# A change to a kernel

A Trainium2 kernel in raw Bass. Each change is traced through the code before it is run; then its result is given, and at the end why.

## The inputs

From the reference program:

~~~python
D_MODEL = 1024
BATCH = 1
SEQ = 256
DEPTH = 1
HEAD_DIM = 64
MIX_WIDTH = D_MODEL
FOX_WIDTH = MIX_WIDTH // 2
SB_WIDTH = MIX_WIDTH - FOX_WIDTH
N_FOX_HEADS = FOX_WIDTH // HEAD_DIM
N_SB_HEADS = SB_WIDTH // HEAD_DIM
IN_PROJ_WIDTH = 3 * FOX_WIDTH + 3 * SB_WIDTH + N_FOX_HEADS
Q_BLOCK = 128
N_MEM = 256
N_XATTN_HEADS = 4
XATTN_HEAD_DIM = D_MODEL // N_XATTN_HEADS
N_GROUPS = 4
EXPERTS_PER_GROUP = 4
N_EXPERTS = N_GROUPS * EXPERTS_PER_GROUP
TOP_K_IN_GROUP = 2
D_FF_EXPERT = D_MODEL // 4
EPS = 1e-6
DEPTH_2 = 2
GRID_W = 64
CTX_LEN = 256
F_GROUPS = 4
F_GROUP_DIM = D_MODEL // 16
F_WIDTH = F_GROUPS * F_GROUP_DIM
M_HEADS = 4
M_HEAD_DIM = 3 * D_MODEL // 32
M_WIDTH = M_HEADS * M_HEAD_DIM
M_CHUNK = 64
K_CONV = 5
A_HEADS = 4
A_NOPE = 64
A_ROPE = 32
A_V = 3 * D_MODEL // 32
A_WIDTH = A_HEADS * A_V
Q_LORA = D_MODEL // 4
KV_LORA = D_MODEL // 8
ROPE_THETA = 10000.0
MLP_HIDDEN = 4 * D_MODEL
MIX_WIDTH_2 = F_WIDTH + M_WIDTH + A_WIDTH
_drawn_inputs = setup_inputs
def setup_inputs(seed=0):
    out = dict(first_inputs(seed))
    for name, value in second_inputs(seed + 1).items():
        if name != "x":
            out[name + "_2"] = value
    return out
def setup_inputs(seed=0):
    import zlib
    import numpy as np
    out = dict(_drawn_inputs(seed))
    spreads = {}
    factors = {'norm_fox_out': 2.827,
     'norm_sb_out': 2.868,
     'norm_xattn': 8.0,
     'norm_mem': 8.0,
     'norm_ffn': 3.016,
     'b_router_group': 64.0,
     'b_router_expert': 6.702,
     'norm_final': 2.692,
     'g_norm1_2': 8.0,
     'g_norm2_2': 4.611,
     'g_mlstm_2': 27.814,
     'g_q_norm_2': 8.0,
     'g_kv_norm_2': 8.0}
    for name, (base, spread) in spreads.items():
        noise = np.random.default_rng([zlib.crc32(name.encode()), seed]).standard_normal(out[name].shape)
        drawn = base * np.exp(spread * noise) if base else spread * noise
        out[name] = __import__('jax').numpy.asarray(drawn.astype(out[name].dtype))
    for name, factor in factors.items():
        out[name] = (out[name] * factor).astype(out[name].dtype)
    return out
~~~

## The kernel

This version passes the check below. Parts that the changes do not touch are left out, as marked.

~~~python
from contextlib import ExitStack
import numpy as np
import concourse.bass as bass
from concourse import mybir
F32 = mybir.dt.float32
F32R = mybir.dt.float32r
ALU = mybir.AluOpType
ACT = mybir.ActivationFunctionType
AX_X = mybir.AxisListType.X
P = 128
D = 1024
KT = D // P
# ... lines 13 to 28 left out
AHEAD = 3
CTX, LAT, ALL = slice(0, T), slice(T, 2 * T), slice(0, 2 * T)
# ... lines 31 to 33 left out
LAYER_PIECES = 1 + N_IN2 + N_OUT2 + N_UPDN
# ... lines 35 to 43 left out
S_L = S_MOE + N_MOE
# ... lines 45 to 114 left out
N_CROWD = 3 * EG
GROUP_PIECES = 6 * EG
CROWD_AT = N_PIECES
def unit_pieces():
    order = [("gate", 0), ("up", 0)]
    for n in range(N_UNIT):
        if n + 1 < N_UNIT:
            order += [("gate", n + 1), ("up", n + 1)]
        order.append(("down", n))
    return order
MOE_ORDER = [(0, j) for j in range(GROUP_PIECES - 1)]
GU, DN = [], []
UNIT_DOWN = [S_MOE + 4 + 3 * a for a in range(N_UNIT - 1)]
for _e in range(N_CROWD + 1):
    if _e < N_CROWD:
        GU.append(S_MOE + len(MOE_ORDER))
        MOE_ORDER += [(1 + _e // EG, 6 * (_e % EG) + _j) for _j in range(4)]
    if _e == 0:
        UNIT_DOWN.append(S_MOE + len(MOE_ORDER))
        MOE_ORDER.append((0, GROUP_PIECES - 1))
    else:
        DN.append(S_MOE + len(MOE_ORDER))
        MOE_ORDER += [(1 + (_e - 1) // EG, 6 * ((_e - 1) % EG) + 4 + _j) for _j in range(2)]
assert len(MOE_ORDER) == N_MOE
N_MOD = 48
MOD_QK = 6
MOD_FOX = range(0, 8)
MOD_OUT, MOD_XQ, MOD_XO = 1, 3, 0
# ... lines 143 to 151 stand in the diff
        MOD_ORDER += [(1, 16 + 4 * _i + 2 * _j), (1, 17 + 4 * _i + 2 * _j), (0, MOD_LATE + 2 * _i + _j)]
MOD_ORDER += [(1, t) for t in range(8)] + [(1, t) for t in range(32, 48)] + [(1, t) for t in range(8, 16)]
UNITS = [("fox", h, None) for h in range(NF)] + [("xat", h, None) for h in range(NX)]
for _l in range(NL):
    if _l == 0:
        UNITS += [(f"mctx{_l}", h, None) for h in range(MH)]
    UNITS += [(f"mlat{_l}", h, q) for h in range(MH) for q in range(TB)]
UNIT0 = {}
for _i, _u in enumerate(UNITS):
    UNIT0.setdefault(_u[0], _i)
class Jobs:
    def __init__(self):
        self.first, self.engines, self.counted = {}, [], []
    def add(self, phase, count, engine, counted=True):
        self.first[phase] = len(self.engines)
        self.engines += [engine] * count
        self.counted += [counted] * count
    def number(self, phase, j=0):
        return self.first[phase] + j
    def full(self, n):
        return self.counted[: n + 1].count(True)
    def emptied(self, n):
        engine = self.engines[n]
        if engine.startswith("mlstm"):
            return "ml_sum", MH * (int(engine[-1]) + 1)
        return f"job_emptied_{engine}", self.engines[: n + 1].count(engine)
JOBS = Jobs()
for _phase, _count, _engine in [("qk", 8, "act"), ("v", 4, "act"), ("xkv", 8, "act"), ("out1", 4, "dve"),
# ... lines 180 to 191 left out
def build(nc, w_stream, mod_stream, c_rows, ml_dram, table_in, small_in, x_in, mem_in, ctx_in, out):
    with ExitStack() as stack:
        sems = {}
        def S(name):
            if name not in sems:
                sems[name] = stack.enter_context(nc.semaphore(name))
            return sems[name]
        base = (nc.sbuf_base + 31) // 32 * 32
        top = [0]
        def at(name, shape, off, dtype=F32):
            n = int(np.prod(shape[1:]))
            return nc.alloc_sbuf_tensor_at(name, list(shape), dtype, offset=base + 4 * off)
# ... lines 204 to 236 left out
        w0 = take(16464)
        assert base + 4 * top[0] <= nc.sbuf_top, (base + 4 * top[0], nc.sbuf_top)
# ... lines 239 to 274 left out
        mo = at("mo", [MD, MH, 512], w0 + 9808)
        va = at("va", [P, 4, 384], w0 + 11856)
        yfh = at("yfh", [P, 2, 512], w0 + 11856, F32R)
        pf = at("pf", [P, 2, 512], w0 + 13392)
        yf = pf
        yfl = at("yfl", [P, 2, 512], w0 + 13392, F32R)
        cq = at("cq", [P, 2, 512], w0 + 14416)
        ckv = at("ckv", [P, 512], w0 + 15440)
        kr = at("kr", [MD, 512], w0 + 15952)
        ya = at("ya", [MD, MH, 512], w0 + 14416)
        hh = at("hh", [P, MC, 512], w0, F32R)
        hl = at("hl", [P, MC, 512], w0 + 8192, F32R)
        rt = small[:, 96:224].rearrange("p (b c) -> p b c", b=TB)
        emax = small[:, 96:128].rearrange("p (d q h) -> p d q h", d=2, q=4)
        hden = small[:, 128:136].rearrange("p (d q) -> p d q", d=2)
        hvar = small[:, 136:140]
        hroot = small[:, 140:144]
        gsum, gcomb, eps2 = small[:, 232:240], small[:, 240:248], small[:, 248:249]
        prob = [sq[:, i, :] for i in range(2)]
        probT = [sq[:, 2 + i, :] for i in range(2)]
        fa = sq[:, 0:2, :].rearrange("p a (b c) -> p a b c", b=TB)
        rows = [rows_buf[32 * d:32 * d + MH] for d in range(2)]
        pair = [stack.enter_context(nc.psum_tensor(f"pair{i}", [P, 1024], F32)) for i in range(4)]
        bank = [pair[i // 2][:, 512 * (i % 2):512 * (i % 2) + 512] for i in range(8)]
        uh_f32 = at("uh_f32", [P, KT, 2 * T], uh_at)
        late_slot = [at("mod_w0", [P, 1024], lw_at), at("mod_w1", [P, 1024], sq_at + 2048)]
        late_c = at("mod_c", [P, 2, 1024], rows_at + 512)
        mod_w = [[uh_f32[:, 4 * k:4 * k + 4, CTX] for k in range(2)], [late_slot[k][:, :] for k in range(2)]]
        mod_c = [[uv[:, 4 * k:4 * k + 4, CTX] for k in range(2)], [late_c[:, k, :] for k in range(2)]]
# ... lines 304 to 312 stand in the diff
                return qk_w[g % 2], qk_c
            return (fox_w[g % 2], fox_c) if g < MOD_QK + len(MOD_FOX) else (mod_w[0][g % 2], mod_c[0])
        def tab(name, rows=P):
            a, n = COL[name]
            return table[0:rows, a:a + n]
        def ltab(name):
            a, n = LCOL[name]
            return lw[:, a:a + n]
        ident, ones = tab("ident"), tab("ones")
        row_ident = [ident[32 * d:32 * d + MH, 32 * d:32 * d + MH] for d in range(2)]
        m_ge = tab("m_ge").rearrange("p (k t) -> p k t", k=2)
        rt_bank = bank[JOBS.number("moe_y", 3) % 4]
        gate_banks = [bank[6], bank[JOBS.number("moe_y", 2) % 4]]
        turn_banks = [bank[JOBS.number("moe_y", 0) % 4], bank[JOBS.number("moe_y", 1) % 4], bank[6], bank[7]]
        rt_count, rt_rank, rt_root = rt_bank[:, 336:340], rt_bank[:, 340:348], rt_bank[:, 348:350]
        slot_of, slot_sums = bank[7][:, 0:T], bank[7][:, T:T + 24]
        slots = route[:, 64:82].rearrange("p (g c) -> p g c", g=3)
        tok_v = route[:, 48:60].rearrange("p (b c) -> p b c", b=TB)
        dest = route[:, 44:46].rearrange("p (b c) -> p b c", b=TB)
        lead_w = route[:, 32:40].rearrange("p (b c) -> p b c", b=TB)
        def tok_major(x, b, f):
            c = T + f % 2 * P
            return x[:, 4 * b + f // 2, c:c + P]
        def tok_chunk(x, c):
            return x[:, 2 * c:2 * c + 2, LAT]
        def crowd(g):
            return slice((g - 1) * P, g * P)
        TRI = [(0, 0), (1, 1), (0, 1)]
        def tri(c):
# ... lines 342 to 351 left out
        class Chain:
# ... lines 353 to 360 left out
            def end(self, turns):
                assert self.n - self.start == self.per, (self.n - self.start, self.per)
# ... lines 363 to 376 left out
        def ml_pair(l, h):
            return pair[mlb(l, 2 * (h % 2)) // 2][:, :].rearrange("p (d t) -> p d t", d=2)
# ... lines 379 to 438 left out
        def _(pool):
# ... lines 440 to 444 left out
            def load_c(dst):
                for k in range(2):
                    src = c_all[:, k * 1024:(k + 1) * 1024].to_broadcast([P, 1024])
                    if len(dst[k].shape) == 3:
                        src = src.rearrange("p (a b) -> p a b", a=4)
                    pool.dma_start(dst[k], src).then_inc(S("mod_c_in"), 16)
            def load_w(dst, g, first):
                if g >= first + 2:
                    pool.wait_ge(S("mod_used"), g - 1)
                src = mod_stream[g]
                if len(dst.shape) == 3:
                    src = src.rearrange("p (a b) -> p a b", a=4)
                pool.dma_start(dst, src).then_inc(S(f"mod_in{g % 2}"), 16)
            load_c(qk_c)
            for g in range(MOD_QK):
                load_w(qk_w[g % 2], g, 0)
            pool.wait_ge(S("u_v"), normed("mem")[1])
            pool.dma_start(res[:, :, CTX], ctx_in).then_inc(S("ctx_in"), 16)
            pool.wait_ge(S("job_full"), JOBS.full(JOBS.number("v", 3)))
            load_c(fox_c)
            for g in range(MOD_QK, MOD_QK + len(MOD_FOX)):
                load_w(fox_w[g % 2], g, 0)
            pool.wait_ge(S("job_full"), JOBS.full(JOBS.number("xkv", 7)))
            load_c(mod_c[0])
            for g in range(MOD_QK + len(MOD_FOX), MOD_IN):
                load_w(mod_w[0][g % 2], g, 0)
            pool.wait_ge(S("crowd_y_lo"), 3)
            load_w(in_w[1], MOD_IN + 1, MOD_IN)
# ... lines 473 to 482 stand in the diff
                    pool.wait_ge(S("ml_e"), 8)
                cols = lin_cols(l)
                pool.dma_start(rb(l, h, k, cols), ml_dram[l, :, h, cols].rearrange("(o d) t -> o d t", o=1)
                               .to_broadcast([P, 2, cols.stop - cols.start])).then_inc(S(f"rb_in{h}_{k}"), 16)
            for l in range(NL):
                cols = lin_cols(l)
                for d in range(2):
                    pool.wait_ge(S("ml_rows"), 2 * l + d + 1)
                    pool.dma_start(ml_dram[l, d], rows[d][:, 3, :]).then_inc(S("rows_out"), 16)
                pool.wait_ge(S("rows_out"), 32 * (l + 1))
                pool.wait_ge(S("gcol_full"), 2 * l + 2)
                for k in range(2):
                    row_load(l, 2, k)
                pool.wait_ge(S("job_full"), JOBS.full(JOBS.number(f"va_{l}", 3)))
                row_load(l, 0, 0)
                if l:
                    row_load(l, 3, 0)
                pool.wait_ge(S("sm_s"), UNIT0["mlat1"] if l == 0 else len(UNITS))
                pool.wait_ge(S("conv_done"), 8 * l + 8)
                for h, k in ((0, 1), (1, 0), (1, 1)):
                    row_load(l, h, k)
                if l:
                    row_load(l, 3, 1)
                else:
                    for k in range(2):
                        row_load(l, 3, k)
                for j in range(2):
                    pool.wait_ge(S("u_l"), U_AT[f"y_{l}"] + MH + j + 1)
                    for q in range(4):
                        for dst, src in ((uh, yfh), (ul, yfl)):
                            pool.tensor_copy(dst[MD:P, 4 * j + q, cols],
                                             src[32 * q:32 * q + 32, j, cols]).then_inc(S("y_moved"), 1)
# ... lines 515 to 522 stand in the diff
        def _(act):
            ch = Chain(act, "act_step")
            hi_at = [0]
            hi_end = [S_MOE]
            def hi_part(s, landed, used):
                act.wait_ge(S(f"piece_in{s}"), landed)
                if used is not None:
                    act.wait_ge(S("piece_used"), used)
                act.activation(wh[:, s, :], ring[:, s, :], ACT.Copy).then_inc(S("w_hi"), 1)
            def split(to):
                while hi_at[0] <= min(to, hi_end[0] - 1):
                    n = hi_at[0]
                    hi_part(n % RING, 16 * (n // RING + 1), n - 3 if n >= RING else None)
                    hi_at[0] += 1
            def split_turn(i, per, base, lo, hi):
                for j in range(lo, hi + 1):
                    n = base + j
                    hi_part(n % RING, i * (4 * per) + 16 * (n // RING + 1), i * per + (n - 3))
            def square(name, t, src, p, n, after=True):
                if t == 0 and name not in LOOPED:
                    dst = sq[0:p, 3, 0:n]
                else:
                    dst = sq[0:p, t % 2, 0:n]
                    if t >= 3:
                        act.wait_ge(S("norm_add"), ADD_AT[name] + t - 2)
                if len(src.shape) == 3:
                    dst = dst.rearrange("p (a t) -> p a t", a=src.shape[1])
                act.activation(dst, src, ACT.Square).then_inc(S("norm_sq"), 1)
            def root(name, p, n, width, dst=None, eps=None):
# ... lines 552 to 624 left out
            for i in range(NF + 1):
                if i < NF:
# ... lines 627 to 629 left out
                    if i == 0:
                        act.wait_ge(S("mod_used"), MOD_QK)
# ... lines 632 to 721 left out
            def crowd_out(g):
                act.wait_ge(S("crowd_y"), g)
                act.activation(xgh[:, :, crowd(g)], pair[3][:, :].rearrange("p (f t) -> p f t", f=KT),
# ... lines 725 to 775 left out
            for l in range(NL):
                cols = lin_cols(l)
                n = cols.stop - cols.start
                p0 = S_L + l * LAYER_PIECES + 1
                if l:
                    root(f"n1_{l}", P, 2 * T, D)
                round_mod(l, 0)
                for j in range(8):
                    split(p0 + j + AHEAD)
                    if l == 0 and j == 1:
                        for t in range(4):
                            square("fin1", t, res[:, 2 * t:2 * t + 2, LAT], P, 512)
                    if l == 0 and j == 5:
                        root("fin1", P, T, D, sq[:, 2, 0:T])
                    if j in (2, 3):
                        log1p_rows(rows[j - 2][:, 1, :], rows[j - 2][:, 2, :], "ml_f", 2 * l + j - 1, "ml_ln")
                    b = full(act, f"mqk_{l}", j)
                    if j == 7:
                        act.activation(kr[64:64 + RD, :], b[MD:MD + RD, :], ACT.Copy)
                    if j < 4 and l:
                        last = act.activation(qkp[:, j, 1, 2:258], b[0:MD, 0:T], ACT.Copy)
                    else:
                        last = act.activation(qkp[:, j, :, 2:258],
                                              b[0:MD, :].rearrange("p (s t) -> p s t", s=2), ACT.Copy)
                    emptied(last, "act")
                split(p0 + 11 + AHEAD)
                for j in range(4):
                    b = full(act, f"mv_{l}", j)
                    emptied(act.activation(mv[:, j, :, 0:MD], b[:, 0:384].rearrange("p (h d) -> p h d", h=MH), ACT.Copy),
                            "act")
# ... lines 806 to 821 stand in the diff
                    emptied(act.activation(cq[:, j, cols], b[:, 0:n], ACT.Copy), "act")
                split(p0 + 18 + AHEAD)
                b = full(act, f"ckv_{l}", 0)
                emptied(act.activation(ckv[:, :], b[:, :], ACT.Copy), "act")
                wait_emptied(act, f"ckv_{l}", 0)
                if l == 0:
                    for j in range(2):
                        square("cq_0", j, cq[:, j, :], P, 512)
                else:
                    square("cq_1", 0, cq[:, :, LAT], P, 512)
# ... lines 832 to 837 stand in the diff
                    act.activation(emax[:, d, :, :], bank[4 + d][:, 16:32].rearrange("p (a b) -> p a b", a=4),
                                   ACT.Exp, scale=-1.0)
                    act.activation(gcol[:, d, :, :], bank[4 + d][:, 0:16].rearrange("p (a b) -> p a b", a=4),
                                   ACT.Copy).then_inc(S("gcol_in"), 1)
                def spectrum(s, phase):
                    sc = slice(cols.start + s * T, cols.start + (s + 1) * T)
                    for ft in range(2):
                        b = full(act, f"{phase}{s}_{l}", ft)
                        if phase == "fa":
                            last = act.activation(fa[:, ft, :, :], b[:, :].rearrange("p (a t) -> p a t", a=2), ACT.Copy)
                        else:
                            last = act.activation(yf[:, ft, sc], b[:, 0:T], ACT.Copy)
                        emptied(last, "act")
                root(f"cq_{l}", P, n, 256)
                square(f"ckv_{l}", 0, ckv[:, :], P, 512)
                spectrum(0, "fa")
                if l:
                    root(f"ckv_{l}", P, 512, 128)
                spectrum(0, "fy")
                if l == 0:
                    root(f"ckv_{l}", P, 512, 128)
                    spectrum(1, "fa")
                    spectrum(1, "fy")
                for h in range(MH):
                    b = full(act, f"uq_{l}", h)
                    emptied(act.activation(qa[:, h, cols], b[0:MD, 0:n], ACT.Copy, scale=MD ** -0.5), "act")
                for h in range(MH):
                    b = full(act, f"kn_{l}", h)
                    emptied(act.activation(ka[0:64, h, :], b[0:64, :], ACT.Copy), "act")
# ... lines 867 to 930 left out
                for m in range(KT + lag):
                    if m < KT:
                        split(p0 + N_IN2 + min(m, KT - 2) + AHEAD)
# ... lines 934 to 936 left out
                split(p0 + N_IN2 + KT - 1 + AHEAD)
                root(f"n2_{l}", P, n, D)
                round_mod(l, 1)
                for half, name in enumerate("ab"):
                    pu = p0 + N_IN2 + N_OUT2 + half * 32
                    b0, f0 = JOBS.number(f"up{name}_{l}"), JOBS.full(JOBS.number(f"up{name}_{l}"))
                    h0 = (2 * l + half) * MC
# ... lines 944 to 960 left out
                    if half == 0:
# ... lines 962 to 986 left out
        def _(pe):
# ... lines 988 to 1392 left out
            for l in range(NL):
                cols = lin_cols(l)
                n = cols.stop - cols.start
                p0 = S_L + l * LAYER_PIECES + 1
# ... lines 1397 to 1405 left out
                if l == 0:
                    outs = [(lambda: bank[4], P, "ml_g_full"), (lambda: claim("mqk_0", 0)[0:MD, :], MD, "job_full"),
                            (lambda: claim("mqk_0", 1)[0:MD, :], MD, "job_full")]
                    parts(p0 - 1)
                    pe.wait_ge(S("w_lo"), p0 + 2)
                    def half(ready, cc, j, k):
                        o, m, _ = outs[j]
                        pe.wait_ge(S("u_l"), U_AT[ready] + k + 1)
                        return prod(o[:, cc], p0 - 1 + j, k, uh[:, k, cc], ul[:, k, cc], k == 0, k == KT - 1, m=m,
                                    skip_group_check=True)
                    for j in range(3):
                        outs[j] = (outs[j][0](),) + outs[j][1:]
                        for k in range(3):
                            half("c1_0", CTX, j, k)
                    for k in range(3, KT):
                        if k == 5:
                            norm("n1_0", P, T)
                        for j in range(3):
                            half("c1_0", CTX, j, k)
                    for k in range(KT):
                        for j in range(3):
                            if k == KT - 1 and j:
                                begun.append(p0 - 1 + j)
                            last = half("n1_0", LAT, j, k)
                            if k == KT - 1:
                                last.then_inc(S(outs[j][2]), 1)
                else:
                    b = [claim(f"mqk_{l}", j) for j in range(2)]
                    together(f"n1_{l}", p0 - 1, [(bank[4][:, :], P, ALL, True, "ml_g_full"),
                                                 (b[0][0:MD, 0:n], MD, cols, True, "job_full"),
                                                 (b[1][0:MD, 0:n], MD, cols, True, "job_full")])
                for j in range(2, 8):
                    if l == 0 and j == 4:
                        norm("fin1", P, T)
                    tiles_of(f"mqk_{l}", j, p0 + j, MD if j < 7 else P, cols if j < 4 else ALL)
                banks = [claim(f"mv_{l}", j) for j in range(4)]
                for s in range(4):
                    parts(p0 + 8 + s)
                    for tb in range(4):
                        for k in range(2):
                            t = slice(tb * P, (tb + 1) * P)
                            last = prod_t(banks[tb][:, 0:384], p0 + 8 + s, k * 384, 384, uh[:, 2 * s + k, t],
                                          ul[:, 2 * s + k, t], s + k == 0, s == 3 and k == 1)
                        if s == 3:
                            finish(last)
                for j in range(4):
                    tiles_of(f"mo_{l}", j, p0 + 12 + j, MD, cols)
                for j in range(2):
                    tiles_of(f"cq_{l}", j, p0 + 16 + j, P, cols)
                tiles_of(f"ckv_{l}", 0, p0 + 18, P, ALL)
                for j in range(2):
                    tiles_of(f"pf_{l}", j, p0 + 19 + j, P, cols)
                for d in range(2):
                    pe.wait_ge(S("ml_rows"), 2 * l + d + 1)
                    for kb in range(4):
                        for k, r in enumerate((0, 4)):
                            last = mm(bank[4 + d][:, 16 * k + kb * MH:16 * k + (kb + 1) * MH],
                                      rows[d][:, r, kb * P:(kb + 1) * P], row_ident[d], start=True, stop=True)
                    last.then_inc(S("gcol_full"), 1)
                cn = tab("cn").rearrange("p (b n) -> p b n", b=2)
                sn = tab("sn").rearrange("p (b n) -> p b n", b=2)
                def spectrum(s, phase):
                    c0 = cols.start + s * T
                    for ft in range(2):
                        b = claim(f"{phase}{s}_{l}", ft)
                        wait_emptied(pe, f"pf_{l}" if phase == "fa" else f"fa{s}_{l}", ft)
                        for nb in range(TB):
                            if phase == "fa":
                                last = mm(b[:, nb * T:(nb + 1) * T], pf[:, ft, c0 + nb * P:c0 + (nb + 1) * P],
                                          tab("cdsd"), start=True, stop=True)
                            else:
                                mm(b[:, 0:T], fa[:, ft, nb, 0:P], cn[:, nb, :], start=(nb == 0), stop=False)
                                last = mm(b[:, 0:T], fa[:, ft, nb, P:2 * P], sn[:, nb, :], start=False, stop=(nb == 1))
                        finish(last)
                norm(f"cq_{l}", P, n)
                spectrum(0, "fa")
                if l == 0:
                    spectrum(0, "fy")
                pe.wait_ge(S("norm_rstd"), NORM[f"cq_{l}"] + 1)
                norm(f"ckv_{l}", P, 512)
                if l == 0:
                    spectrum(1, "fa")
                    spectrum(1, "fy")
                else:
                    spectrum(0, "fy")
                pe.wait_ge(S("norm_out"), normed(f"cq_{l}")[1])
                pe.wait_ge(S(f"lw_in{l}"), 16)
                uq = ltab("uq").rearrange("p (k c) -> p k c", k=2)
                for h in range(MH):
                    b = claim(f"uq_{l}", h)
                    for k in range(2):
                        last = mm(b[0:MD, 0:n], uq[:, k, h * MD:(h + 1) * MD], cq[:, k, cols],
                                  start=(k == 0), stop=(k == 1))
                    finish(last)
                for h in range(MH + 1):
                    b = claim(f"rot_{l}", h)
                    if h < MH:
                        wait_emptied(pe, f"uq_{l}", h)
                    src = qa[:, h, LAT] if h < MH else kr[:, LAT]
                    finish(mm(b[0:MD, 0:T], tab("rot", MD), src, start=True, stop=True))
                pe.wait_ge(S("norm_out"), normed(f"ckv_{l}")[1])
                ukv = ltab("ukv")
                for h in range(MH):
                    b = claim(f"kn_{l}", h)
                    finish(mm(b[0:64, :], ukv[:, h * 64:(h + 1) * 64], ckv[:, :], start=True, stop=True))
# ... lines 1511 to 1563 left out
                s = p0 + N_IN2
# ... lines 1565 to 1590 left out
                for half, name in enumerate("ab"):
                    pu = p0 + N_IN2 + N_OUT2 + half * 32
                    b0 = JOBS.number(f"up{name}_{l}")
                    e_dve, e_act = JOBS.emptied(b0 - 1)[1], JOBS.emptied(b0)[1]
                    if half == 0:
# ... lines 1596 to 1602 left out
                    with pe.Fori(1 if half == 0 else 0, MC // 4) as i:
# ... lines 1604 to 1614 left out
                    ready = 2 + MC * (2 * l + half)
# ... lines 1616 to 1630 left out
        def _(dve):
# ... lines 1632 to 1638 left out
            def split(to):
                while lo_at[0] <= min(to, lo_end[0] - 1):
                    lo_part(lo_at[0] % RING, lo_at[0] + 1)
                    lo_at[0] += 1
# ... lines 1643 to 1728 left out
            def dot(l, k, which, out, spent_to):
                dve.tensor_tensor_reduce(out=spent_to, in0=mod_w[l][k], in1=mod_c[l][which], scale=1.0, scalar=0.0,
                                         op0=ALU.mult, op1=ALU.add, accum_out=out)
            def mod_last(l, k, which, out):
                return dve.tensor_tensor_reduce(out=mod_w[l][k], in0=mod_w[l][k], in1=mod_c[l][which], scale=1.0,
                                                scalar=0.0, op0=ALU.mult, op1=ALU.add, accum_out=out)
            def mod_tiles(n, spent_to):
                for _ in range(n):
                    g = mod_at[0]
                    k = g % 2
                    dve.wait_ge(S(f"mod_in{k}"), 16 * (g // 2 + 1))
                    if g:
                        dve.wait_ge(S("mod_used"), g)
                    if g in MOD_STAGES:
                        dve.wait_ge(S("mod_c_in"), 32 * (MOD_STAGES.index(g) + 1))
                    w, c = mod_buffers(g)
                    for which in (1, 0):
                        last = dve.tensor_tensor_reduce(out=w if which == 0 else spent_to, in0=w, in1=c[which], scale=1.0,
                                                        scalar=0.0, op0=ALU.mult, op1=ALU.add,
                                                        accum_out=modv[:, 2 * g + which:2 * g + which + 1])
                    last.then_inc(S("mod_used"), 1)
                    mod_at[0] += 1
            for s in range(8):
# ... lines 1752 to 1756 left out
                if s >= 5:
                    mod_tiles(1, spent[:, :, :])
# ... lines 1759 to 1761 left out
            for s in range(MOD_QK - 3):
                mod_tiles(1, spent[:, :, :])
# ... lines 1764 to 1779 left out
            for i in range(NF + 2):
# ... lines 1781 to 1784 left out
                if i in MOD_FOX:
                    mod_tiles(1, spent[:, :, :])
# ... lines 1787 to 1824 left out
            def add_to_res(phase, name, first, mods, gain, hi, lo, v):
                for s in range(4):
                    split(first + 2 * s + AHEAD)
                    if s < mods:
                        mod_tiles(1, spent[:, :, :])
# ... lines 1830 to 1844 left out
            for s in range(4):
                split(S_XQ + 2 * s + AHEAD)
                if s < MOD_XQ:
                    mod_tiles(1, spent[:, :, :])
# ... lines 1849 to 1960 left out
            dve.wait_ge(S("mod_used"), MOD_MOE)
# ... lines 1962 to 1966 left out
            dve.memset(modv[:, 2 * N_MOD:4 * N_MOD], 0.0).then_inc(S("macc_out"), 1)
# ... lines 1968 to 1983 left out
            for a in range(N_UNIT):
# ... lines 1985 to 1994 left out
                mod_tiles(MOD_UNIT[a], spent[:, :, :])
# ... lines 1996 to 2007 left out
            def crowd_out(g):
                dve.wait_ge(S("crowd_y_hi"), g)
                tt(xgl[:, :, crowd(g)], pair[3][:, :].rearrange("p (f t) -> p f t", f=KT), xgh[:, :, crowd(g)].bitcast(F32),
# ... lines 2011 to 2028 left out
            dve.wait_ge(S("mod_used"), MOD_IN)
# ... lines 2030 to 2058 left out
            def mod_bias(l, first=0, last=N_MOD, gains=range(2)):
                m = slice(2 * (N_MOD * l + first), 2 * (N_MOD * l + last))
                ch.link(tt(modv[:, m], modv[:, m], tab("b_mod")[:, m], ALU.add))
                for k2 in gains:
                    c = 2 * (l * 48 + 8 + 24 * k2)
                    ch.link(stt(gmod[:, 2 * l + k2, :], modv[:, c:c + 16], 1.0, tab(f"g{k2 + 1}_{l}"),
                                ALU.add, ALU.mult))
# ... lines 2066 to 2084 left out
            for l in range(NL):
                cols = lin_cols(l)
                n = cols.stop - cols.start
                p0 = S_L + l * LAYER_PIECES + 1
                norm_mod(l, 0)
                split(p0 + 3)
# ... lines 2091 to 2112 left out
                                                           data1=rr[:, src, r], initial=init, op0=op,
                                                           op1=ALU.bypass))
                    scan(2, 1, ALU.add)
                    ch.link(tt(rr[:, 0, :], rr[:, 0, :], rr[:, 2, :], ALU.subtract))
                    scan(3, 0, ALU.max)
                    ch.link(tt(rr[:, 4, :], rr[:, 2, :], rr[:, 3, :], ALU.add))
                    ts(rr[:, 3, :], rr[:, 3, :], -1.0, None, ALU.mult).then_inc(S("ml_rows"), 1)
                taps = tab(f"conv_{l}", MD).rearrange("p (h t) -> p h t", h=8)
                def conv(j):
                    wait_emptied(dve, f"mqk_{l}", j)
                    segs = slice(0, 2) if (l == 0 or j >= 4) else slice(1, 2)
                    cc = cols if j < 4 else ALL
                    o = qc[:, j, cc].rearrange("p (s t) -> p s t", t=T)
                    ch.link(ts(o, qkp[:, j, segs, 0:T], taps[:, j, 0:1], None, ALU.mult))
                    for t in range(1, 5):
                        last = stt(o, qkp[:, j, segs, t:t + T], taps[:, j, t:t + 1], o, ALU.mult, ALU.add)
                        if t < 4:
                            ch.link(last)
                    last.then_inc(S("conv_sum"), 1)
                for j in range(16):
                    split(p0 + j + AHEAD)
                    if j < 2:
                        gate_bias(j)
                    if 2 <= j < 10:
                        conv(j - 2)
                    if j in (11, 13):
                        gate_rows((j - 11) // 2)
                    if l == 0 and j == 1:
                        add_squares("fin1", 512)
# ... lines 2142 to 2153 stand in the diff
                split(p0 + 20 + AHEAD)
                g = tab(f"g_qn_{l}")
                dve.wait_ge(S("norm_rstd"), NORM[f"cq_{l}"] + 1)
                for j in range(2):
                    last = stt(cq[:, j, cols], cq[:, j, cols], g[:, j:j + 1], rstd[:, 0:n], ALU.mult, ALU.mult)
                last.then_inc(S("norm_out"), 1)
                dve.wait_ge(S("norm_rstd"), NORM[f"ckv_{l}"] + 1)
                stt(ckv[:, :], ckv[:, :], tab(f"g_kvn_{l}"), rstd[:, :], ALU.mult, ALU.mult).then_inc(S("norm_out"), 1)
                for h in range(MH + 1):
                    b = full(dve, f"rot_{l}", h)
                    o = qa[:, h, LAT] if h < MH else kr[:, LAT]
                    t1 = sq[0:MD, 2 + h // 2, (h % 2) * T:(h % 2 + 1) * T]
                    tt(t1, b[0:MD, 0:T], tab("sin", MD), ALU.mult)
                    ch.link(tt(o, o, tab("cos", MD), ALU.mult))
                    emptied(tt(o, o, t1, ALU.add), "dve")
                dve.wait_ge(S("job_emptied_dve"), JOBS.emptied(JOBS.number(f"rot_{l}", MH))[1])
                for h in range(MH):
                    last = dve.tensor_copy(ka[64:96, h, :], kr[64:96, :])
                last.then_inc(S("mla_keys"), 1)
                units = range(UNIT0["mctx0"], UNIT0["mlat1"]) if l == 0 else range(UNIT0["mlat1"], len(UNITS))
                for i in range(units.start, units.stop + 2):
                    if i < units.stop:
                        neg_max(i)
                        divide(i)
                    if i >= units.start + 2:
                        out_of(i - 2)
                dve.wait_ge(S("sm_out"), units.stop)
                def rest_y(i):
# ... lines 2182 to 2228 left out
                    stt(mo[:, h, cols], bank[6 + h % 2][0:MD, cols], gm[:, h:h + 1], mo[:, h, cols], ALU.mult,
                        ALU.mult).then_inc(S("u_v"), 1)
                def head_rest(h):
                    rest(f"y_{l}", MH + 2 + h,
                         [(ul[0:MD, MH + h, cols], mo[:, h, cols], uh[0:MD, MH + h, cols], None)])
                args(0, 0)
                for t, (h, kb) in enumerate(ML_STEPS):
                    if t + 1 < len(ML_STEPS):
                        args(*ML_STEPS[t + 1])
                    weigh(h, kb)
                    if h == 0 and kb < 3:
                        rest_y(2 * kb)
                        rest_y(2 * kb + 1)
                    if kb == 0 and h:
                        head_quot(h - 1)
                    if kb == 1 and h >= 2:
                        head_rest(h - 2)
                    if kb == 3 and h:
                        head_value(h - 1)
                head_quot(MH - 1)
                head_rest(MH - 2)
                head_value(MH - 1)
                head_rest(MH - 1)
                def gated(l, m, b, chunk):
                    for which, cc in ((1, CTX), (0, LAT)):
                        if l and which:
                            continue
                        c = 2 * (l * 48 + 8 * chunk + m) + which
# ... lines 2257 to 2273 stand in the diff
                    for j in range(2):
                        dve.memset(small[:, 94 + j:95 + j], 0.0).then_inc(S("hid_lo"), 1)
                for half, name in enumerate("ab"):
                    pu = p0 + N_IN2 + N_OUT2 + half * 32
                    h0 = (2 * l + half) * MC
                    split(pu + AHEAD - 1)
                    g0 = N_MOD + 24 * half
                    kept = 1 + 8 * half
                    def late_one(i, j):
                        if half == 0:
# ... lines 2284 to 2291 stand in the diff
                        mod_last(1, t % 2, 0, macc[:, j:j + 1]).then_inc(S("mod_used"), 1)
                        if half == 0 and j % 2:
                            late_gate(i, j // 2)
                    def late_gate(i, j):
                        t = 3 * j + 2
                        g = MOD_LATE + t
                        dve.wait_ge(S(f"mod_in{t % 2}"), i * 48 + 16 * (g // 2 + 1))
                        dve.wait_ge(S("mod_used"), i * 6 + g)
                        dot(1, t % 2, 1, macc[:, 2 * j + 5:2 * j + 6], pair[2][:, :])
                        mod_last(1, t % 2, 0, macc[:, 2 * j + 4:2 * j + 5]).then_inc(S("mod_used"), 1)
                    def late_one_keep(i):
                        if half == 0:
                            dve.wait_ge(S("mod_used"), i * 6 + (MOD_LATE + 6))
                            dve.tensor_copy(modv[:, bass.ds(i * 4 + 2 * MOD_LATE, 4)], macc[:, 4:8])
                        else:
                            dve.wait_ge(S("mod_used"), i * 4 + (g0 + 4))
                        dve.tensor_copy(modv[:, bass.ds(i * 8 + (2 * N_MOD + 32 + 32 * half), 8)]
                                        .rearrange("p (a b) -> p a b", b=2)[:, :, 0:1],
                                        macc[:, 0:4].rearrange("p (a b) -> p a b", b=1)).then_inc(S("macc_out"), 1)
                    def late_two(i, j):
                        g = g0 + 16 + j
                        dve.wait_ge(S(f"mod_in{j}"), i * 16 + 16 * (g // 2 + 1))
                        dve.wait_ge(S("mod_used"), i * 2 + g)
                        if j == 0:
                            dve.wait_ge(S("macc_out"), i + (kept + 4))
                        dot(1, j, 1, macc[:, 2 * j + 1:2 * j + 2], pair[2][:, :])
                        mod_last(1, j, 0, macc[:, 2 * j:2 * j + 1]).then_inc(S("mod_used"), 1)
                    def late_two_keep(i):
                        dve.wait_ge(S("mod_used"), i * 2 + (g0 + 18))
                        dve.tensor_copy(modv[:, bass.ds(i * 4 + (2 * N_MOD + 16 * half), 4)],
# ... lines 2322 to 2334 left out
                    if l == 0 and half == 0:
                        dve.wait_ge(S("macc_out"), 1 + 4)
                        mod_bias(0, MOD_LATE, N_MOD, ())
                    lo_at[0] = pu + MC + AHEAD
                    pd = pu + MC
                    nxt = ("n1_1" if l == 0 else "fin2") if half else None
                    b0, f0 = JOBS.number(f"dn{name}_{l}"), JOBS.full(JOBS.number(f"dn{name}_{l}"))
                    if nxt:
                        dve.wait_ge(S("hid_lo"), 2 + MC * (2 * l + half + 1))
# ... lines 2344 to 2379 left out
                    elif nxt:
# ... lines 2381 to 2386 left out
                        mod_bias(1)
# ... lines 2388 to 2402 left out
def pack(inputs):
# ... lines 2404 to 2435 left out
    for l in range(NL):
# ... lines 2437 to 2450 left out
        for half in range(2):
            slots += fm(f["w_up_2"][l], half * FF // 2, (half + 1) * FF // 2) + list(wd[half])
    assert len(slots) == N_PIECES
    for e in range(NE):
        both = np.concatenate([f["w_exp_gate"][0, e], f["w_exp_up"][0, e]], 1).reshape(4, 2, P, 512)
        slots += list(both.transpose(0, 2, 1, 3).reshape(4, P, PIECE)) + downs[e]
    stream = np.stack(slots)
    assert stream.shape == (N_PIECES + N_MOE, P, PIECE), stream.shape
# ... lines 2459 to 2484 left out
    for axis in range(2):
        pos = (t // 64 if axis == 0 else t % 64).astype(np.float32)
        for half in range(2):
            for i in range(nf):
                r = axis * 16 + half * 8 + i
                ang[r] = pos * freqs[i]
                other = axis * 16 + (1 - half) * 8 + i
                rot[64 + other, 64 + r] = -1.0 if half == 0 else 1.0
# ... lines 2493 to 2522 left out
        for i, row in enumerate((0, 64, 32, 96)):
# ... lines 2524 to 2545 left out
~~~

## The check

Each version is built for the chip and then run in the instruction-level simulator with its race detector on. The run must end, and the outputs must be finite and agree with the reference within bounds. A version can fail by a data race, a semaphore race, a deadlock, NaN or inf, wrong values, a read of memory that it has not written, or a refusal by the build. The simulator fills memory that was never written with NaN and refuses most reads of bytes that still belong to an earlier tile.

## Change 1, to the kernel above

~~~diff
--- before.py
+++ after.py
@@ -143,9 +143,10 @@
 MOD_MOE = MOD_QK + len(MOD_FOX) + MOD_OUT + MOD_XQ + MOD_XO
 MOD_UNIT = (0, 1, 1, 1, 1, 1, 1, 0)
 MOD_IN = MOD_MOE + sum(MOD_UNIT)
-MOD_LATE = MOD_IN + 16
-MOD_STAGES = (0, MOD_QK, MOD_QK + len(MOD_FOX), MOD_IN, MOD_LATE)
-assert MOD_STAGES[3:] == (24, 40)
+MOD_OUT2 = MOD_IN + 10
+MOD_LATE = MOD_OUT2 + 6
+MOD_STAGES = (0, MOD_QK, MOD_QK + len(MOD_FOX), MOD_IN, MOD_OUT2)
+assert (MOD_IN, MOD_LATE) == (24, 40)
 MOD_ORDER = [(0, t) for t in range(MOD_LATE)]
 for _i in range(4):
     for _j in range(2):
@@ -304,9 +305,10 @@
         fox_w = [uh_f32[:, 4 * k:4 * k + 4, LAT] for k in range(2)]
         fox_c = [uv[:, 4 * k:4 * k + 4, LAT] for k in range(2)]
         in_c = at("in_c", [P, 2, 1024], w0 + 11856)
-        in_w = [at("in_w0", [P, 1024], w0 + 13904)[:, :], late_slot[0][:, :]]
-        in_spent = at("in_spent", [P, 1024], w0 + 10832)
+        in_w = [at("in_w0", [P, 1024], w0)[:, :], late_slot[0][:, :]]
         def mod_buffers(g):
+            if g >= MOD_OUT2:
+                return mod_w[1][g % 2], mod_c[1]
             if g >= MOD_IN:
                 return in_w[g % 2], [in_c[:, k, :] for k in range(2)]
             if g < MOD_QK:
@@ -473,10 +475,11 @@
             sem, count = JOBS.emptied(JOBS.number("moe_y", 3))
             pool.wait_ge(S(sem), count)
             load_c([in_c[:, k, :] for k in range(2)])
+            pool.wait_ge(S("conv_sum"), 2)
             load_w(in_w[0], MOD_IN, MOD_IN)
-            for g in range(MOD_IN + 2, MOD_LATE):
+            for g in range(MOD_IN + 2, MOD_OUT2):
                 load_w(in_w[g % 2], g, MOD_IN)
-            pool.wait_ge(S("mod_used"), MOD_LATE)
+            pool.wait_ge(S("mod_used"), MOD_OUT2)
             pool.dma_start(lw[:, :], small_in[0]).then_inc(S("lw_in0"), 16)
             def row_load(l, h, k):
                 if l == 0 and h == 3:
@@ -515,8 +518,8 @@
                 if l + 1 < NL:
                     pool.wait_ge(S("job_full"), JOBS.full(JOBS.number(f"out_{l}", 0)))
                     load_c(mod_c[l + 1])
-                    for g in range(MOD_LATE, 2 * N_MOD):
-                        load_w(mod_w[l + 1][g % 2], g, MOD_LATE)
+                    for g in range(MOD_OUT2, 2 * N_MOD):
+                        load_w(mod_w[l + 1][g % 2], g, MOD_OUT2)
                     pool.wait_ge(S("mod_used"), (l + 2) * N_MOD)
                     pool.dma_start(lw[:, :], small_in[l + 1]).then_inc(S(f"lw_in{l + 1}"), 16)
         @block.scalar
@@ -806,16 +809,12 @@
                 for j in range(4):
                     split(p0 + 12 + j + AHEAD)
                     b = full(act, f"mo_{l}", j)
-                    if l == 0 and j == 2:
-                        act.wait_ge(S("mod_used"), MOD_IN + 11)
                     emptied(act.activation(mo[:, j, cols], b[0:MD, 0:n], ACT.Sigmoid), "act")
                 for j in range(8):
                     cc = cols if j < 4 else ALL
                     act.wait_ge(S("conv_sum"), 8 * l + j + 1)
                     act.activation(qc[:, j, cc], qc[:, j, cc], ACT.Silu).then_inc(S("conv_done"), 1)
                 act.preload_act_table_set("natural_log_exp_and_others")
-                if l == 0:
-                    act.wait_ge(S("mod_used"), MOD_LATE)
                 for j in range(2):
                     split(p0 + 16 + j + AHEAD)
                     b = full(act, f"cq_{l}", j)
@@ -832,6 +831,8 @@
                 for j in range(2):
                     split(p0 + 19 + j + AHEAD)
                     b = full(act, f"pf_{l}", j)
+                    if l == 0 and j == 0:
+                        act.wait_ge(S("mod_used"), MOD_OUT2)
                     emptied(act.activation(pf[:, j, cols], b[:, 0:n], ACT.Copy), "act")
                 for d in range(2):
                     act.wait_ge(S("gcol_full"), 2 * l + d + 1)
@@ -2142,12 +2143,18 @@
                     if l == 0 and j == 10:
                         mod_bias(0, 16, MOD_IN, ())
                         dve.wait_ge(S("norm_rstd"), NORM["fin1"] + 1)
-                    if l == 0:
-                        mod_tiles(1, in_spent[:, :] if j < 11 else pair[3][:, :])
+                    if l == 0 and j >= 9:
+                        mod_tiles(1, pair[3][:, :])
                     if l == 0 and 10 <= j < 14:
                         for k in (2 * j - 20, 2 * j - 19):
                             stt(res[:, k, LAT], res[:, k, LAT], tab("g_fin1")[:, k:k + 1], sq[:, 2, 0:T], ALU.mult,
                                 ALU.mult).then_inc(S("fin1_tile"), 1)
+                split(p0 + 16 + AHEAD)
+                if l == 0:
+                    mod_tiles(1, pair[3][:, :])
+                split(p0 + 17 + AHEAD)
+                if l == 0:
+                    mod_tiles(2, pair[3][:, :])
                 split(p0 + 18 + AHEAD)
                 if l == 0:
                     add_squares("cq_0", 512)
@@ -2257,17 +2264,19 @@
                         src = b[:, cc] if l == 0 else b[:, 0:T]
                         last = stt(res[:, m, cc], src, modv[:, c:c + 1], res[:, m, cc], ALU.mult, ALU.add)
                     return last
-                if l == 0:
-                    dve.wait_ge(S("mod_used"), MOD_LATE)
-                    mod_bias(0, MOD_IN, MOD_LATE, (1,))
                 for m in range(KT):
                     split(p0 + N_IN2 + min(m, KT - 2) + AHEAD)
                     b = full(dve, f"out_{l}", m)
                     emptied(gated(l, m, b, 2), "dve")
+                    if l == 0 and m >= 2:
+                        mod_tiles(1, pair[2][:, :])
                     if m >= 2 + l:
                         add_square(f"n2_{l}", m - 1 - l, P, n)
                 for m in range(KT - 1 - l, KT):
                     add_square(f"n2_{l}", m, P, n)
+                if l == 0:
+                    dve.wait_ge(S("mod_used"), MOD_LATE)
+                    mod_bias(0, MOD_IN, MOD_LATE, (1,))
                 split(p0 + N_IN2 + KT - 1 + AHEAD)
                 norm_mod(l, 1)
                 if l == 0:
@@ -2284,8 +2293,6 @@
                             t, turn, g = j + j // 2, 6, MOD_LATE + j + j // 2
                         else:
                             t, turn, g = j, 4, g0 + j
-                        if half == 0 and j == 0:
-                            dve.wait_ge(S("mod_c_in"), 32 * len(MOD_STAGES))
                         dve.wait_ge(S(f"mod_in{t % 2}"), i * (8 * turn) + 16 * (g // 2 + 1))
                         if j == 0:
                             dve.wait_ge(S("macc_out"), i + kept)
~~~

### Trace

1. The hunks in order.
 - Constants: adds `MOD_OUT2 = MOD_IN + 10` = 34, `MOD_LATE` stays 40, last stage starts at 34.
 - Buffers: `in_w0` moves from w0+13904 to w0; `in_spent` (w0+10832..11856) goes; `mod_buffers` gives `mod_w[1]`, `mod_c[1]` from g=34.
 - Pool, before layers: adds wait `conv_sum` 2 before tile 24; loop ends at 34; `lw` load waits `mod_used` 34.
 - Pool, late: `load_w` starts at 34.
 - ACT: drops waits before `mo` j=2 and before `cq`; adds `mod_used` 34 before `pf` j=0.
 - DVE, QKV part: tiles only at j>=9, then 1 and 2 more, spending into `pair[3]`.
 - DVE, out part: a tile at each m>=2 into `pair[2]`; `mod_bias(0, MOD_IN, MOD_LATE, (1,))` moves behind the loop.
 - DVE `late_one`: drops the `mod_c_in` wait.

2. Tile counts. j=9..15 gives 7 tiles, 24..30. One more after `split(p0 + 16 + AHEAD)` is 31, two more are 32 and 33. The total is 34 = `MOD_OUT2`. In the out loop m=2..7 gives six, 34..39, so `mod_at` ends at 40 = `MOD_LATE`. The assert holds: 24 and 24+10+6 = 40. `MOD_ORDER` still begins with `(0, t)` for t in range(40), so stream content and modv columns agree.

3. `mod_c_in`. Is the fifth stage waited for correctly? `load_c` runs five times (qk, fox, mod_c[0], in_c, mod_c[1]), two DMAs of 16 each: 160. At g=34 the index is 4, so the wait is 32*5 = 160. The last `load_c` is issued after Pool has seen `mod_used` 34, hence after the stage-3 wait for 128. The removed `late_one` wait is replaced by one earlier on the same engine.

4. `mod_in0` and `mod_in1`. Tile 24 waits `mod_in0` at 16*13; even tiles 0..24 are 13. Tile 25 was loaded earlier into `in_w[1]` on `mod_in1`. Tile 26: `g >= first + 2` with first 24, so `mod_used` 25, meaning tile 24 is consumed. Middle, 33: waits `mod_used` 32, so tile 31 is finished. Tiles 34 and 35 go without their own wait, but Pool passed `mod_used` 34. Tile 36 waits 35. Tile 40 now waits 39; `late_one` at i=0 waits 16*21 on `mod_in0`, and even tiles 0..40 are 21. No semaphore has two loads in flight.

5. What lies at w0? The declarations of `qkp`, `qc` and `mv` are left out. `qkp` is indexed [j, 2, 0:260], 520 words a j. If `qkp` starts the region, in_w0's 1024 words lie in j=0 and j=1. Those are read by conv(0) and conv(1), whose last op carries `last.then_inc(S("conv_sum"), 1)`; every earlier op in a conv is chained. Pool's `wait_ge(S("conv_sum"), 2)` then comes after the last reader. The placement cannot be confirmed from printed lines, but the count fits it.
 Could the zero pads of `qkp` be lost for layer 1? `hh` is also at w0 and 16*512 words long, so layer 0's MLP overwrites them anyway; a setup for each layer must already exist.

6. Later users of w0 in layer 0. Row broadcasts come on Pool behind `mod_used` 34. ACT's `qa` and `ka` writes come after `pf` j=0, which now waits 34. DVE's own writes come after its tiles. Any of these may overlay w0 safely.

7. Waits removed from ACT. `mo` occupies w0+9808..11856 and `in_c` starts at 11856, so with `in_spent` gone nothing modular overlaps it. `cq` starts at 14416; `in_c` ends at 13904. `ckv` and `kr` are higher. `pf` at 13392..14416 does overlap `in_c`, and its first write now has `act.wait_ge(S("mod_used"), MOD_OUT2)`. `va` at 11856 also overlaps `in_c`; its job lies behind `pf`.
 Did the old wait protect something else? `square("cq_0", ...)` writes `sq` slots 1/3. DVE still reads `sq[:, 2, 0:T]` at j 10..13, a different slot. The fin1 squares were added at DVE j=1, and ACT's Silu needs `conv_sum` 8, which DVE reaches at j=9. `rstd` is rewritten by `root("cq_0")` only after ACT's `mod_used` 34 wait at `pf` j=0, behind all ten tiles.

8. `pair[3]` from j=9. The fin1 norm's bank is in left-out code; could it be 6 or 7? DVE formerly touched `pair[3]` only after `norm_rstd` for fin1 at j=10. At j=9 `conv(7)` runs first and does `wait_emptied(dve, "mqk_0", 7)`. ACT empties job 7 after `root("fin1")` at its j==5, and ACT is strict FIFO per the Trainium skill's PSUM page. So the root's PSUM read is already over, and PE's sum before it. At the other end, tiles 31..33 precede `add_squares("cq_0")`, whose sum `norm("cq_0")` should need. Jobs appear on banks 0..3 and gcol on 4 and 5, so nothing else printed meets 6 or 7.

9. `pair[2]` in the out loop. Full `out_0` jobs need every y, so the mLSTM readers of banks 4 and 5 are over by m=2. gcol copies on ACT were long before. Where `norm("n2_0")` sums is not printed. During n1_0 the PE holds bank 4 for the gates while calling `norm`, so bank 4 is not the norm bank; bank 5 cannot be excluded outright, although the former use of `pair[3]` only after fin1's norm points to 6 or 7. The output is fp32, legal in PSUM, with both tensor inputs in SBUF.

10. The late buffers. `late_slot` and `late_c` were loaded after `job_full` of out_0 job 0 before too; only the tile numbers change. The `lw` consumers of layer 0 have the same protection as earlier. In `mod_w[1]` both dots are in order and `mod_used` is raised by the last.

11. Deadlock? ACT at `pf` j=0 waits for tile 33. DVE reaches it after `split(p0 + 17 + AHEAD)`, needing ACT's hi part p0+20; ACT has already done `split(p0 + 19 + AHEAD)`, p0+22. That split needs `piece_used` p0+19, which comes with pf_0's first matmul, behind ckv, whose lo part p0+18 DVE makes at j=15. PE's pf_0 needs p0+19, made in the next DVE split. Tiles in between wait only for Pool, which waits for `conv_sum` 2 (DVE j=3) and `mod_used`. In the out loop, tile 34 waits for Pool after out_0 job 0; the y copies precede it. Neither forms a cycle.

12. Values. `gated` uses chunk 2, tiles 16..23, biased at j=10 and untouched by the change. `mod_bias(0, 24, 40, (1,))` reads tiles 24..39 after `mod_used` 40 and makes gmod from column 64, tiles 32..39, before `norm_mod(l, 1)`. The late bias still covers 40..47.

13. Weighing. All printed counts, overlays and waits agree. The riskiest new access is the DMA of tile 24 into w0, closed by `pool.wait_ge(S("conv_sum"), 2)` if `qkp` starts there; next is `pair[3]` at j=9, closed by conv(7)'s `wait_emptied`. The residual doubt is unseen layout and the norm bank, which would show as a data race. The forecast is a pass.

Verdict before the run: it passes the check (chance of passing: 82 in 100).

### Result

The version failed with a data race.

~~~text
PsumBankConflict: PSUM bank conflict (core 0): PE WRITE(pair3) and the earlier DVE WRITE(pair3) both use PSUM bank 7, partitions 0-31, and nothing orders them: the earlier instruction is DVE instruction #784 and engine PE is only synchronized with DVE instructions through #779.
Prior Instruction I-12730 : DVE TENSOR_TENSOR_REDUCE wait:S[mod_used]>=33 out=[dt.float32@pair3_set:[[1024, 128], [1, 1024]], dt.float32@modv_64_set+67:[[192, 128], [1, 1]]] in=[dt.float32@mod_w0_123_set:[[1024, 128], [1, 1024]], dt.float32@in_c_126_set+1024:[[2048, 128], [1, 1024]], 0, 1] isa_opcode=174 verify=True op_name=TENSOR_TENSOR_REDUCE rd1_en=True subdim=0 shape=CustomDveShape.TTSS imm2=0.0 row=1 perf_max=0 stateful=False 
Current Instruction I-8229 :  PE Matmult wait:S[norm_sq]>=34 out=[dt.float32@pair3_set+512:[[1024, 128], [1, 512]]] in=[dt.float32@sq_55_set+1536:[[2560, 128], [1, 512]], dt.float32@table_49_set:[[3974, 128], [1, 128]]] start_tensor_calc=True stop_tensor_calc=False tile_size=(128, 128) tile_position=(0, 0) 
~~~

## Trying a fix

The earlier write, DVE #784, writes `modv` column 67 = 2*33+1: it is tile 33's first product, spent into `pair[3]`, banks 6 and 7. The PE matmul writes bank 7 from `sq` slot 3 (1536 = 3*512) after `norm_sq` 34, so it opens the sum of `cq_0`. `square` sends t = 0 straight to slot 3; that matmul needs no DVE addition, contrary to step 8. The change set this off by removing ACT's `mod_used` wait ahead of `cq`, which held the squares behind all tiles; the new one at `pf` j=0 follows them. A repair has to order the first square after tile 33. Moving the `pf` wait in front of the squares does so and still covers `pf`. In the out loop the tiles use banks 4 and 5, likely clear of the norm bank.

~~~diff
--- before.py
+++ after.py
@@ -825,4 +825,5 @@
                 wait_emptied(act, f"ckv_{l}", 0)
                 if l == 0:
+                    act.wait_ge(S("mod_used"), MOD_OUT2)
                     for j in range(2):
                         square("cq_0", j, cq[:, j, :], P, 512)
@@ -832,6 +833,4 @@
                     split(p0 + 19 + j + AHEAD)
                     b = full(act, f"pf_{l}", j)
-                    if l == 0 and j == 0:
-                        act.wait_ge(S("mod_used"), MOD_OUT2)
                     emptied(act.activation(pf[:, j, cols], b[:, 0:n], ACT.Copy), "act")
                 for d in range(2):
~~~

`mod_used` 34 comes from tile 33's second product, so the squares, and through `norm_sq` the PE sum, follow every write to `pair[3]`. No cycle appears: DVE needs high parts through p0+20 for tile 33, and ACT's `split(p0 + 18 + AHEAD)` has already made p0+21. Pool needs only `conv_sum` 2 and earlier tiles. What remains is the out loop's use of `pair[2]`, not reached by the failing run, where unseen bank use could still collide. Chance of passing: 83 in 100.

The patched version failed with a data race.

~~~text
PsumBankConflict: PSUM bank conflict (core 0): PE WRITE(pair2) and the earlier DVE WRITE(pair2) both use PSUM bank 5, partitions 0-31, and nothing orders them: the earlier instruction is DVE instruction #1016 and engine PE is only synchronized with DVE instructions through #997. Two engines may not access one 2048-byte PSUM bank within the same 32-partition quadrant at the same time, reads included and whether or not their bytes overlap (here partitions 0-127 on DVE and 0-127 on PE): the bank is one single-ported RAM per partition and the hardware does not arbitrate. On trn2 the NEFF runs to completion and NRT reports TRAINIUM_NC_ERROR_TYPE_PSUM_COLLISION (NRT_EXEC_COMPLETED_WITH_ERR, code 1004), a colliding read can return corrupted data and a colliding Activation or DVE write is mostly dropped; measured for every pairing of a PE write, an Activation read or write and a DVE read or write in one block, clean across quadrants and across banks. Order the two with a semaphore wait, or put them on different banks. (neuron-cc's scheduler fences such pairs, in a pass concourse does not run
~~~

### A second try, on top of the first

The first fault is gone, since the run now reaches the out loop; the hope that its banks were clear was wrong. DVE #1016 writes `pair2`, and PE, synchronized only through DVE #997, writes bank 5 after it. The message is cut before the instructions, so it does not name the PE matmul. The change's `mod_tiles(1, pair[2][:, :])` sets it off: formerly `pair[2]` was spent into only behind `norm_mod(l, 1)`. A repair has to take the products off PSUM or order PE behind them. Scratch in SBUF needs no bank. The words of `pf`, w0+13392 to 14416, held `yfl`, whose Pool copies precede every full `out_0` job, and are next written as `hl`.

~~~diff
--- before.py
+++ after.py
@@ -306,4 +306,5 @@
         fox_c = [uv[:, 4 * k:4 * k + 4, LAT] for k in range(2)]
         in_c = at("in_c", [P, 2, 1024], w0 + 11856)
+        out_spent = at("out_spent", [P, 1024], w0 + 13392)
         in_w = [at("in_w0", [P, 1024], w0)[:, :], late_slot[0][:, :]]
         def mod_buffers(g):
@@ -2269,5 +2270,5 @@
                     emptied(gated(l, m, b, 2), "dve")
                     if l == 0 and m >= 2:
-                        mod_tiles(1, pair[2][:, :])
+                        mod_tiles(1, out_spent[:, :])
                     if m >= 2 + l:
                         add_square(f"n2_{l}", m - 1 - l, P, n)
~~~

The out loop's tiles no longer touch PSUM. The 1024 words fit exactly between `va` and `cq`; `mod_used` separates one tile's products from the next, and the wait for `MOD_LATE` stands before the MLP reuses the words. No wait is added, so no new deadlock. The risk is a left-out tensor over those words that some engine still uses in the out loop, or a further fault behind this one. Chance of passing: 80 in 100.

The patched version passed the check.

The last run confirms that both collisions are gone in the simulator; the patched version was not run on a chip. The patch cures the fault, but ACT's `cq_0` squares no longer overlap tiles 31..33, although PE's first matmul alone had to wait. So the first try's "A repair has to order the first square after tile 33" is too strict: an order on that matmul, or scratch in SBUF, would also do. The second try's two ways leave out a third that its message names, which is to use different banks. The first try's "Pool needs only `conv_sum` 2 and earlier tiles" is false: Pool also waits for `moe_y` job 3 and, ahead of tile 25, for `crowd_y_lo` 3. The second matmul's identity stayed open, and what else lies over `out_spent` was a guess at left-out lines.

## Why change 1 failed

The rule for both faults: a bank used as discard space is in use like any other, so a matmul on it needs an order against the discarded writes, though nobody reads them. Before the change, ACT's wait for `MOD_LATE` ahead of the cq copies gave that order to `pair[3]`. For `pair[2]`, the printed discards began only in the MLP, behind `norm_mod(l, 1)`.

The Trainium skill's PSUM page settles the chip: TensorE and VectorE on one bank and quadrant at once raise `PSUM_COLLISION`, and the VectorE write is mostly dropped. If the DVE write lands after the opening matmul instead, it can overwrite the partial sum. So on a chip the run can end with that error or with a wrong sum; it was not run on one.

The trace in hindsight. Step 8 went wrong. It held that tiles 31..33 "precede `add_squares("cq_0")`, whose sum `norm("cq_0")` should need". That covers only a matmul which reads DVE's sum; that the norm's first matmul needs it was assumed.

Step 7 asked whether the removed wait protected something else, but checked only `sq` and `rstd`, not the PSUM scratch. The old choice `in_spent[:, :] if j < 11 else pair[3][:, :]`, together with ACT's wait for `MOD_LATE` before the cq copies, marked out a window between the fin1 and cq norms. Following ACT from the cq copy to `square("cq_0", 0, ...)` and on to PE shows nothing that waits for tiles 32 and 33 once the wait sits at `pf`: the nearest DVE work that PE must wait for is the lo part p0+20 for its `pf` job, made in the split just before `mod_tiles(2, pair[3][:, :])`.

Step 9 also closed on an inference: it took 6 or 7 as likely for the `n2_0` norm from the former use of `pair[3]`, left bank 5 open, and never traced when PE's first n2 matmul could start. The second run showed a PE write to bank 5 that nothing orders behind a DVE write to `pair[2]`. Which PE instruction made it was not printed. The patched version takes the out loop's discards off PSUM, so it does not depend on that answer.

Step 13 called `pair[3]` at j=9 closed by conv(7)'s `wait_emptied`. That wait orders only the start of the window, not its end.

To carry over. When a wait is removed or moved later while PSUM is used as discard space, or discards move to an earlier phase, follow what is ordered across engines: each access by another engine to the same bank and quadrant must be ordered before or after each discarded write. Here that includes the first matmul of the norm.
